# A change to a kernel

A Trainium2 kernel in raw Bass. Each change is traced through the code before it is run; then its result is given, and at the end why.

## The inputs

From the reference program:

~~~python
D_MODEL = 1024
BATCH = 1
SEQ = 128
DEPTH = 2
DEC_BATCH = 1
DEC_SEQ = 512
PAST_LEN = 128
GRID_W = 64
CHUNK = 128
N_MIXERS = 2
N_A = (DEPTH + 1) // 2
N_B = DEPTH // 2
A_HEADS = 4
A_DV = D_MODEL // A_HEADS
A_DK = A_DV // 2
A_IN = 2 * A_HEADS * A_DK + 2 * A_HEADS * A_DV + 4 * A_HEADS
A_FBIAS_LO = 3.0
A_FBIAS_HI = 6.0
B_HEADS = 8
B_DK = D_MODEL // B_HEADS
B_DV = 2 * D_MODEL // B_HEADS
B_IN = 2 * B_HEADS * B_DK + 2 * B_HEADS * B_DV
B_DECAY_BASE = 5.0
ROPE_BASE = 10000.0
D_FF = ((8 * D_MODEL // 3 + 127) // 128) * 128
CONV_W = 3
EPS = 1e-6
kernel_name = 'hybrid_mlstm_retention_diffusion_step'
F32 = jnp.float32
_drawn_inputs = setup_inputs
def setup_inputs(seed: int = 0) -> dict:
    key = jax.random.key(seed)
    ks = jax.random.split(key, 32)
    nrm = lambda k, shape, s: jax.random.normal(k, shape, F32) * s
    f_bias = jnp.linspace(A_FBIAS_LO, A_FBIAS_HI, A_HEADS, dtype=F32)
    b_gate = nrm(ks[10], (N_A, 4, A_HEADS), 0.1)
    b_gate = b_gate.at[:, 1].add(f_bias).at[:, 3].add(f_bias)
    decay = B_DECAY_BASE + jnp.arange(B_HEADS, dtype=F32) + nrm(ks[14], (N_B, 2, B_HEADS), 0.1)
    return {
        'x_prompt': nrm(ks[0], (BATCH, SEQ, D_MODEL), 1.0),
        'x_sample': nrm(ks[1], (DEC_BATCH, DEC_SEQ, D_MODEL), 1.0),
        'state_mlstm_C': nrm(ks[2], (DEC_BATCH, N_A, 2, A_HEADS, A_DK, A_DV), 0.5),
        'state_mlstm_n': nrm(ks[3], (DEC_BATCH, N_A, 2, A_HEADS, A_DK), 0.5),
        'state_mlstm_m': nrm(ks[4], (DEC_BATCH, N_A, 2, A_HEADS), 1.0),
        'state_ret_S': nrm(ks[5], (DEC_BATCH, N_B, 2, B_HEADS, B_DK, B_DV), 1.0),
        'c': nrm(ks[6], (DEC_BATCH, D_MODEL), 1.0),
        'c_ctx': nrm(ks[7], (D_MODEL,), 1.0),
        'norm_gain': 1.0 + nrm(ks[8], (DEPTH, 4, D_MODEL), 0.02),
        'ada_w': nrm(ks[9], (DEPTH, D_MODEL, 6 * D_MODEL), 0.5 * D_MODEL ** -0.5),
        'ada_b': nrm(ks[11], (DEPTH, 6 * D_MODEL), 0.1),
        'ml_w_in': nrm(ks[12], (N_A, D_MODEL, A_IN), D_MODEL ** -0.5),
        'ml_b_gate': b_gate,
        'ml_norm': 1.0 + nrm(ks[13], (N_A, A_HEADS, A_DV), 0.02),
        'ml_w_out': nrm(ks[15], (N_A, A_HEADS * A_DV, D_MODEL), (A_HEADS * A_DV) ** -0.5),
        'ret_w_in': nrm(ks[16], (N_B, D_MODEL, B_IN), D_MODEL ** -0.5),
        'ret_decay': decay,
        'ret_norm': 1.0 + nrm(ks[17], (N_B, B_HEADS, B_DV), 0.02),
        'ret_w_out': nrm(ks[18], (N_B, B_HEADS * B_DV, D_MODEL), (B_HEADS * B_DV) ** -0.5),
        'ffn_w_up': nrm(ks[19], (DEPTH, D_MODEL, 2 * D_FF), D_MODEL ** -0.5),
        'ffn_conv': nrm(ks[20], (DEPTH, CONV_W, 2 * D_FF), 0.5),
        'ffn_conv_b': nrm(ks[21], (DEPTH, 2 * D_FF), 0.02),
        'ffn_w_down': nrm(ks[22], (DEPTH, D_FF, D_MODEL), D_FF ** -0.5),
    }
def setup_inputs(seed=0):
    import zlib
    import numpy as np
    out = dict(_drawn_inputs(seed))
    spreads = {}
    factors = {'ml_norm': 7.803, 'ret_norm': 8.0, 'ffn_conv_b': 4.188}
    for name, (base, spread) in spreads.items():
        noise = np.random.default_rng([zlib.crc32(name.encode()), seed]).standard_normal(out[name].shape)
        drawn = base * np.exp(spread * noise) if base else spread * noise
        out[name] = __import__('jax').numpy.asarray(drawn.astype(out[name].dtype))
    for name, factor in factors.items():
        out[name] = (out[name] * factor).astype(out[name].dtype)
    return out
~~~

## The kernel

This version passes the check below. Parts that the changes do not touch are left out, as marked.

~~~python
from contextlib import ExitStack, contextmanager
import math
import numpy as np
import concourse.bass as bass
from concourse import mybir
F32 = mybir.dt.float32
F32R = mybir.dt.float32r
ACT = mybir.ActivationFunctionType
ALU = mybir.AluOpType
ds = bass.ds
P = 128
D_MODEL = 1024
KT = D_MODEL // P
PROMPT = 128
SAMPLE = 512
TOK = PROMPT + SAMPLE
# ... lines 17 to 25 left out
DK, DV = 128, 256
EPS = 1e-6
SLOTS = 4
UNIT = 2048
# ... lines 30 to 49 left out
def loop(eng, turns, **per_turn):
    starts = {}
    with eng.Fori(0, turns) as i:
# ... lines 53 to 56 left out
    for name, (tally, per) in per_turn.items():
        assert tally.n - starts[name] == per, (name, tally.n - starts[name], per)
        tally.n = starts[name] + per * turns
        tally.turn = None
def hybrid_step(nc, x_prompt, x_sample, st_C, st_n, st_m, st_S, c_lat, c_ctx, norm_gain, ada_w, ada_b,
# ... lines 62 to 64 left out
    with ExitStack() as ctx:
        def sb(name, shape, stack=ctx, dt=F32):
            return stack.enter_context(nc.sbuf_tensor(name, shape, dt))
        def sem(name):
            return ctx.enter_context(nc.semaphore(name))
# ... lines 70 to 78 left out
        sqsum = sb("sqsum", [P, TOK])
        tok_rstd = sb("tok_rstd", [P, CH])
        diag = sb("diag", [P, CH, P])
# ... lines 82 to 90 left out
        row_mem = sb("row_mem", [P, 3, D_MODEL])
# ... lines 92 to 97 left out
        w_high_both = sb("w_high", [P, 2, UNIT], dt=F32R)
# ... lines 99 to 101 left out
        for pair, stack in (((0, 1), ctx), ((2, 3), mixer)):
            with ExitStack() as place:
                ring += [sb(f"ring{s}", [P, UNIT], place) for s in pair]
            low_both = sb(f"ring_low{pair[0]}", [P, 2, UNIT], stack, F32R)
# ... lines 106 to 112 left out
        h_units = hT[:, :, :].rearrange("p a t -> p (a t)").rearrange("p (n m) -> p n m", m=UNIT)
        h_units_high = hT_low[:, :, :].rearrange("p a t -> p (a t)").rearrange("p (n m) -> p n m", m=UNIT)
        xflat = xT[:, :, :].rearrange("p k t -> p (k t)")
        y_tok = xflat.rearrange("p (c m) -> p c m", m=D_MODEL)
        x_tok = uT[:, :, :].rearrange("p k t -> p (k t)").rearrange("p (c m) -> p c m", m=D_MODEL)
        vt_n, kz_n, qz_n = CH * 2 * (DV + 1), CH * DK, (CH - 1) * P
        vt = xflat[:, 0:vt_n].rearrange("p (c h v) -> p c h v", c=CH, h=2)
        kzf, kzb = (xflat[:, vt_n + d * kz_n:vt_n + (d + 1) * kz_n].rearrange("p (c k) -> p c k", k=DK) for d in range(2))
        qz_at = vt_n + 2 * kz_n
        qzf, qzb = (xflat[:, qz_at + d * qz_n:qz_at + (d + 1) * qz_n].rearrange("p (c l) -> p c l", l=P) for d in range(2))
# ... lines 123 to 128 left out
        mlc = hT[:, 8:10, :].rearrange("p a t -> p (a t)")
        wg = hT[:, 10:12, :].rearrange("p a t -> p (a t)")[:, 0:KT * 128].rearrange("p (k b r) -> p k b r", k=KT, b=2)
        rone, rt = hT[0:64, 12, :], hT[0:64, 13, :]
        winter = hT[:, 10:12, :].rearrange("p a t -> p (a t)")[:, 0:2 * (CH - 1) * P].rearrange(
            "p (d c l) -> p d c l", d=2, l=P)
        Cout = hT[:, 12, 0:2 * (DV + 1)].rearrange("p (d v) -> p d v", d=2)
        W = hT[:, 14:16, :].rearrange("p d (c l) -> p d c l", l=P)
        rA = rt
        gbias = sb("gbias", [P, 1], ml_mem)
        m0col = sb("m0col", [64, 1], ml_mem)
        ri = sb("ri", [64, TOK], ml_mem)
        rf = sb("rf", [64, TOK], ml_mem)
        rM = sb("rM", [64, TOK + 1], ml_mem)
        bcol = sb("bcol", [P, CH, 64], ml_mem)
        eqcol = sb("eqcol", [P, CH, 64], ml_mem)
        bound = sb("bound", [P, 2, 4, CH], ml_mem)
        wsdec = sb("wsdec", [P, 2, 2, CH], ml_mem)
        Cst = sb("Cst", [P, 2, 4, DV + 1], ml_mem)
        dn = sb("dn", [P, 2], ml_mem)
        ml_mem.close()
        ret_mem = ExitStack()
        rope = hT[:, 14:16, :].rearrange("p a t -> p (a t)")[:, 0:2 * SAMPLE]
        Dm = ada_mem[:, :, :].rearrange("p s m -> p (s m)").rearrange("p (h l) -> p h l", l=P)
        Pm = diag
        Sout = sqsum[:, 0:2 * DV].rearrange("p (d v) -> p d v", d=2)
        zcol = sb("zcol", [P, 2, B_HEADS], ret_mem)
        cdcol = sb("cdcol", [P, 2, B_HEADS], ret_mem)
        XI = sb("XI", [P, 2, B_HEADS, P], ret_mem)
        Sst = sb("Sst", [P, 2, 4, DV], ret_mem)
        swapped = Sst[:, :, :, :].rearrange("p d s v -> p (d s v)").rearrange("p (q t) -> p q t", t=SAMPLE)
        ret_mem.close()
        turn_mem = ExitStack()
        sb("turn_hole", [P, 4 * B_HEADS], turn_mem)
        turn, turn_low = [], []
        for s in range(2):
            with ExitStack() as place:
                turn.append(sb(f"turn{s}", [P, UNIT], place))
            turn_low.append(sb(f"turn_low{s}", [P, UNIT], turn_mem, F32R))
        turn_mem.close()
        mixer.close()
        start_mem = (turn[0], turn[1], ring[1], ring[2], ring[3])
        START_AT = (0, 1, 2, 3, 4, 0, 1, 3)
        scale_bias = pre_a[:, 1, :, 0]
        ffn_mem = ExitStack()
        w_low = [sb(f"w_low{s}", [P, UNIT], ffn_mem, F32R) for s in range(2)]
        act_high = sb("act_high", [P, max(HALVES), TOK], ffn_mem, F32R)
        act_low = sb("act_low", [P, max(HALVES), TOK], ffn_mem, F32R)
        conv = sq
        square_dump = (sq[:, 0, 0:512], sq[:, 1, 0:512])
        post_rows = ((sqsum[:, 0:512], diag[:, 0:4, :].rearrange("p c l -> p (c l)")),
                     (row_mem[:, 0, 0:512], row_mem[:, 0, 512:1024]))
        pre_rows = (row_mem[:, 1, :], row_mem[:, 2, :])
        gap_places = (y_tok[:, 0:4, WIDE:2 * WIDE], y_tok[:, 0:4, 0:WIDE])
        lead_high_ml = [act[:, 4:8, :].rearrange("p a t -> p (a t)")[:, 0:UNIT] for act in (act_high, act_low)]
        lead_high_ret = [hT_low[:, k:k + 4, :].rearrange("p a t -> p (a t)")[:, 0:UNIT] for k in (0, 4)]
        end_scaled = [ring[c // 4][:, c % 4 * 512:(c % 4 + 1) * 512] for c in range(CH)]
        ffn_mem.close()
        io_mem = ExitStack()
        for s in range(2, SLOTS):
            sb(f"ring_hole{s}", [P, UNIT], io_mem)
        rows = sb("rows", [P, 5, P], io_mem)
        xin = sb("xin", [P, CH, D_MODEL], io_mem)
        io_mem.close()
        krt = hT[:, 0, :]
        early_at = hT[:, 0:8, :].rearrange("p a t -> p (a t)")
# ... lines 194 to 200 stand in the diff
        ATf = AT[:, :, :].rearrange("p b n -> p (b n)")
        def chunks(bank):
            return ATf[:, bank * 512:bank * 512 + TOK].rearrange("p (c l) -> p c l", l=P)
        rstd = ATf[:, 1024:1024 + TOK]
        SPARE_BANKS = (PJ[:, 0, 1, :], PJ[:, 1, 0, :], PJ[:, 1, 1, :])
        FFN_BANKS = (AT[:, 0, :], AT[:, 1, :], AT[:, 2, :], AT[:, 3, :], PJ[:, 0, 0, :])
        END_BANKS = (AT[:, 0, :], AT[:, 2, :], PJ[:, 1, 0, :], PJ[:, 0, 1, :], PJ[:, 1, 1, :])
        PART_BANKS = ((FFN_BANKS, SPARE_BANKS[1:] + (AT[:, 0, :], AT[:, 1, :], AT[:, 2, :])), (FFN_BANKS, END_BANKS))
        FIRST_BANKS = ((PJ[:, 0, 0, :], PJ[:, 0, 1, :], PJ[:, 1, 0, :], PJ[:, 1, 1, :], AT[:, 3, :]),
                       (PJ[:, 0, 0, :],) + END_BANKS[1:])
        OUT_BANKS = ((PJ[:, 0, 0, :], PJ[:, 0, 1, :], PJ[:, 1, 0, :], PJ[:, 1, 1, :], AT[:, 3, :]), END_BANKS)
        TURN_BANKS = (AT[:, 1, :], AT[:, 3, :])
        ADA_BANKS = ((AT[:, 1, :], AT[:, 0, :]),) * 3 + ((AT[:, 0, :],) * 2, (PJ[:, 0, 1, :],) * 2, (AT[:, 1, :], AT[:, 0, :]))
        ring_full = [sem(f"ring_full{s}") for s in range(SLOTS)]
        made = [sem(f"made{s}") for s in range(SLOTS)]
        turned = sem("turned")
        pj_free = [sem("pj_free0"), sem("pj_free1")]
        const_in, rows_in, rows_zero, silu_zero = sem("const_in"), sem("rows_in"), sem("rows_zero"), sem("silu_zero")
        x_in, x_squared = [sem(f"x_in{c}") for c in range(CH)], sem("x_squared")
        start_full, start_made = [sem(f"start_full{n}") for n in range(5)], sem("start_made")
# ... lines 221 to 227 stand in the diff
        prod_ready, ada_done, mod_ready = sem("prod_ready"), sem("ada_done"), sem("mod_ready")
        diag_ready, rstd_full = sem("diag_ready"), sem("rstd_full")
        out_by_vector = sem("out_by_vector")
        silu_ready, out_by_scalar = sem("silu_ready"), sem("out_by_scalar")
        std_ready = sem("std_ready")
        lead_taps, led_out = sem("lead_taps"), sem("led_out")
        hth_ready, htl_ready = sem("hth_ready"), sem("htl_ready")
        scaled_ready, u_ready = sem("scaled_ready"), sem("u_ready")
        conv_begun, gelu_ready, act_ready = sem("conv_begun"), sem("gelu_ready"), sem("act_ready")
        rope_ready, swap_in = sem("rope_ready"), sem("swap_in")
        score_full, p_ready, kz_ready, qz_ready = sem("score_full"), sem("p_ready"), sem("kz_ready"), sem("qz_ready")
        state_in, ds_full, st_ready, state_out = sem("state_in"), sem("ds_full"), sem("st_ready"), sem("state_out")
        ret_state_in = sem("ret_state_in")
        o_full, o_free, var_ready, hstd_ready = sem("o_full"), sem("o_free"), sem("var_ready"), sem("hstd_ready")
        hn_ready, ht_full, h_ready = sem("hn_ready"), sem("ht_full"), sem("h_ready")
        ml_in, ml_zero, rowf_ready, rowe_ready, rowb_ready = (sem("ml_in"), sem("ml_zero"), sem("rowf_ready"),
                                                              sem("rowe_ready"), sem("rowb_ready"))
        rowT_full, bc_full, arg_ready, exp_ready, bcol_ready = (sem("rowT_full"), sem("bc_full"), sem("arg_ready"),
                                                                sem("exp_ready"), sem("bcol_ready"))
        ret_in, ret_arg, ret_exp = sem("ret_in"), sem("ret_arg"), sem("ret_exp")
        out_staged, out_done, m_out = sem("out_staged"), sem("out_done"), sem("m_out")
        x_saved, x_back = sem("x_saved"), sem("x_back")
        run_done, bank_read = sem("run_done"), sem("bank_read")
        out0_full = [sem("out0_full0"), sem("out0_full1")]
        factor_ready, row_out, row_in = sem("factor_ready"), sem("row_out"), sem("row_in")
        y_squared, y_std, t_ready, end_out = sem("y_squared"), sem("y_std"), sem("t_ready"), sem("end_out")
        x_new, x_std, xs_ready, xs_turned = sem("x_new"), sem("x_std"), sem("xs_ready"), sem("xs_turned")
        uh_tok, ul_tok = sem("uh_tok"), sem("ul_tok")
        dve_own, act_own = sem("dve_own"), sem("act_own")
        GROUPS = [A_HEADS // 2, B_HEADS // 2]
        HK = [A_HEADS * DK, B_HEADS * DK]
        HV = [A_HEADS * DV, B_HEADS * DV]
        w_in = [ml_w_in, ret_w_in]
        w_out = [ml_w_out, ret_w_out]
        OUT0_HIGH = (h_units_high[:, 4, :], h_units_high[:, 3, :])
        OUT0_ORDER = (4, 5, 6, 7, 0, 1, 2, 3)
        EVACS_BEFORE_ML = 3
        EVACS_BEFORE_RET = EVACS_BEFORE_ML + 7 * GROUPS[0] + FT - 2
        PARTS = [(0, 0), (0, 16), (0, 32), (1, 0), (1, 16), (1, 32)]
        P_START, P_EARLY, P_OUT, P_GAP, P_TURN = 0, (1, 2), 3, 4, 5
        GAP_N = 2 * KT + KT
        GAP_AT = {0: (0, 1), 3: (2, 3), 6: (4, 5), 9: (6, 7)}
        OUT_STEPS = {0: 1, 2: 2, 3: 3, 5: 4, 6: 5, 8: 6, 9: 7}
        OUT1_SLOT = (2, 3, 0, 1, 2, 3)
        OUT1_UNITS = 8
        TURN_N = GAP_N + KT
        OUT1_N = TURN_N + KT - len(OUT1_SLOT)
        GROUP = ((0, PROMPT), (PROMPT, TOK))
        def late_full(n):
            return n // 2 + 1 - KT // 2
        FFN = (("up", HALVES[0] // 2, 0), ("down", KT // 2, 0), ("up", HALVES[1] // 2, HALVES[0]),
               ("down", KT // 2, HALVES[0]))
        LAST_UNITS = (((0, 0, 4), (0, 4, 4), (0, 8, 2), (1, 0, 4), (1, 4, 4), (1, 8, 2)),
                      ((0, 0, 4), (0, 4, 4), (0, 8, 4), (1, 4, 4), (1, 0, 4), (1, 8, 4)))
        LAST_RUNS = ((0, 0), (0, 1), (1, 0), (1, 1), (0, 2), (1, 2), (0, 3), (1, 3), (0, 4), (1, 4))
        TURN_BEHIND = {(0, 3): 0, (0, 4): 1, (1, 4): 2}
        END_STEPS = (("y", 0), ("x", 0), ("y", 1), ("s", 0), ("x", 1), ("y", 2), ("s", 1), ("u", 0), ("x", 2), ("y", 3),
                     ("s", 2), ("u", 1), ("x", 3), ("y", 4), ("s", 3), ("u", 2), ("x", 4), ("s", 4), ("u", 3), ("u", 4))
        NEXT = ((0, 24), (1, 0), (1, 24))
        RUNS_AT = (0, 15, 70, 105, 160)
        READ_AT = (0, 10, 30, 40)
        ROWS_IN = (96, 192, 288, 352)
        PART_RUNS = CH * len(LAST_UNITS[0])
        LEAD = 2 * P
        block = ctx.enter_context(nc.Block())
        @block.sync
        def _(sp):
            uses = [Tally() for _ in range(SLOTS)]
            def load(slot, src, k, width, outputs):
                if uses[slot].turn is not None or uses[slot].n > 0:
                    sp.wait_ge(made[slot], uses[slot].now())
                dst = ring[slot][:, 0:k * width].rearrange("p (k m) -> p k m", k=k)
                sp.dma_start(dst, src.rearrange("(k p) m -> p k m", p=P)).then_inc(ring_full[slot], 16)
                uses[slot].add(outputs)
            def per(*outputs):
                return {f"s{s}": (uses[s], n) for s, n in enumerate(outputs)}
            splits = [Tally(), Tally()]
            def load_ffn(slot, n, first, up):
                dst = ring[slot][:, :].rearrange("p (b k m) -> p b k m", k=KT, b=2)
                for b in range(2):
                    sp.dma_start(dst[:, b, :, :], up[:, ds(n * P + (first * P + b * D_FF), P)].rearrange(
                        "(k p) m -> p k m", p=P)).then_inc(ring_full[slot], 16)
            def ada_unit(part, k):
                layer, first = PARTS[part]
                return ada_w[layer, k * P:(k + 1) * P, first * P:first * P + UNIT]
            def load_ada(part, k, slot):
                if uses[slot].n > 0:
                    sp.wait_ge(made[slot], uses[slot].now())
                sp.dma_start(ring[slot][:, :], ada_unit(part, k)).then_inc(ring_full[slot], 16)
                uses[slot].add()
            def load_early(n):
                if n >= EARLY:
                    sp.wait_ge(early_made[n % 2], (n - EARLY) // 2 + 1)
                rows_of, places = ada_unit(P_EARLY[n // KT], n % KT), early[n % EARLY]
# ... lines 322 to 328 stand in the diff
            def load_gap(k):
                n = GAP_N + k
                if k < 2:
                    sp.wait_ge(xs_turned, 2 * CH)
                sp.wait_ge(early_made[n % 2], n // 2)
                sp.dma_start(gap_places[n % 2], ada_unit(P_GAP, k).rearrange("p (c m) -> p c m", m=WIDE)
                             ).then_inc(early_full[n % 2], 16)
            def load_turn(k):
                n = TURN_N + k
                sp.wait_ge(early_made[n % 2], n // 2)
                sp.dma_start(turn[n % 2][:, :], ada_unit(P_TURN, k)).then_inc(early_full[n % 2], 16)
            def load_out1(u):
                nh, k0 = u // 4, u % 4 * 4
                src = w_out[1][0, k0 * P:(k0 + 4) * P, nh * WIDE:(nh + 1) * WIDE]
                if u < len(OUT1_SLOT):
                    if u >= 4:
                        sp.wait_ge(run_done, RUNS_AT[2] + CH * (u - 3))
                    load(OUT1_SLOT[u], src, 4, WIDE, 0)
                else:
                    n = OUT1_N + u
                    sp.wait_ge(early_made[n % 2], n // 2)
                    sp.dma_start(turn[n % 2][:, :].rearrange("p (k m) -> p k m", m=WIDE),
                                 src.rearrange("(k p) m -> p k m", p=P)).then_inc(early_full[n % 2], 16)
            sp.wait_ge(rows_zero, 1)
            sp.dma_start(rows[0:96, 1, :], ada_b.rearrange("l (t m) -> (l t) m", m=P)).then_inc(rows_in, 16)
            cr = ffn_conv.rearrange("l w (t m) -> (l w t) m", m=P)
            sp.dma_start(rows[:, 2, :], cr[0:P, :]).then_inc(rows_in, 16)
            sp.dma_start(rows[:, 3, :], cr[P:2 * P, :]).then_inc(rows_in, 16)
            sp.dma_start(rows[0:8, 4, :], cr[2 * P:264, :]).then_inc(rows_in, 16)
            sp.dma_start(rows[8:96, 4, :], ffn_conv_b.rearrange("l (t m) -> (l t) m", m=P)).then_inc(rows_in, 16)
            sp.dma_start(xin[:, 0, :], x_prompt[0]).then_inc(x_in[0], 16)
            for c in range(1, CH):
                sp.dma_start(xin[:, c, :], x_sample[0, (c - 1) * P:c * P, :]).then_inc(x_in[c], 16)
            def load_start(c):
                n = START_AT[c]
                for b in range(2):
                    sp.dma_start(start_mem[n][:, b * D_MODEL:(b + 1) * D_MODEL].rearrange("p (k m) -> p k m", m=P),
                                 ada_w[0, :, (b * KT + c) * P:(b * KT + c + 1) * P].rearrange("(k p) m -> p k m", p=P)
                                 ).then_inc(start_full[n], 16)
            load_start(0)
            load(0, w_in[0][0, :, 0:256], KT, 256, 2)
            for c in range(1, 5):
                load_start(c)
            for c, before in ((5, 0), (6, 1), (7, 3)):
                sp.wait_ge(start_made, before + 1)
                load_start(c)
            for layer in range(DEPTH):
                hk, hv, w = HK[layer], HV[layer], w_in[layer]
                def load_qk(g):
                    load(0, w[0, :, ds(g * 256, 256)], KT, 256, 2)
                    load(1, w[0, :, ds(g * 256 + hk, 256)], KT, 256, 2)
                def load_v(g):
                    load(2, w[0, :, ds(g * 512 + 2 * hk, 256)], KT, 256, CH)
                    load(3, w[0, :, ds(g * 512 + (2 * hk + 256), 256)], KT, 256, 1)
                def load_gates(g):
                    load(0, w[0, :, ds(g * 512 + (2 * hk + hv), 256)], KT, 256, 2)
                    load(1, w[0, :, ds(g * 512 + (2 * hk + hv + 256), 256)], KT, 256, 2)
                def start_up(s):
                    if layer == 0:
                        sp.wait_ge(made[s], uses[s].now())
                    else:
                        sp.wait_ge(run_done, RUNS_AT[2] + CH * (3 + s))
                    load_ffn(s, s, 0, ffn_w_up[layer])
                if layer == 0:
                    load(1, w[0, :, hk:hk + 256], KT, 256, 2)
# ... lines 394 to 469 left out
                for kind, turns, first in FFN:
# ... lines 471 to 487 left out
                    with loop(sp, turns - start, sp0=(splits[0], 1), sp1=(splits[1], 1)) as i:
# ... lines 489 to 504 left out
        def _(pool):
# ... lines 506 to 521 left out
                y = y_tok[:, c, nh * WIDE:(nh + 1) * WIDE]
                out = end_scaled[c] if gap == 3 and nh == 1 else y
                if gap == 3 and nh == 1:
                    pool.wait_ge(bank_read, READ_AT[3] + 15 + c + 1)
                else:
                    pool.wait_ge(y_squared, 10 * gap + CH * nh + c + 1)
                pool.tensor_tensor(out, y, post_rows[min(c, 1)][nh], ALU.mult).then_inc(t_ready, 1)
            pool.memset(rows[:, :, :], 0.0).then_inc(rows_zero, 1)
            pool.memset(silu_c[:, :], 0.0).then_inc(silu_zero, 1)
            with nc.allow_non_contiguous_dma(reason="sixteen decay exponents to every partition"):
                pool.dma_start(dcy[:, 0, :], ret_decay.rearrange("a d h -> a (d h)").to_broadcast(
                    [P, 16])).then_inc(ret_in, 16)
            def save_x(c):
                pool.wait_ge(x_new, CH + c + 1)
                pool.dma_start(saved_rows[:, c, :], x_tok[:, c, :]).then_inc(x_saved, 16)
            saved_rows = x_saved_dram.rearrange("p k t -> p (k t)").rearrange("p (c m) -> p c m", m=D_MODEL)
            for layer in range(DEPTH):
                if layer == 0:
                    pool.memset(wg[:, :, :, :], 0.0).then_inc(ml_zero, 1)
                    pool.memset(gbias[:, :], 0.0).then_inc(ml_zero, 1)
                    pool.memset(m0col[:, :], 0.0).then_inc(ml_zero, 1)
                    pool.memset(rone[:, :], 1.0).then_inc(ml_zero, 1)
                    pool.wait_ge(ml_zero, 4)
                    with nc.allow_non_contiguous_dma(reason="a few gate columns and biases"):
                        gw = ml_w_in[0, :, 2 * HK[0] + 2 * HV[0]:].rearrange("(k p) m -> p k m", p=P)
                        for d in range(2):
                            for kind in range(2):
                                s = (2 * d + kind) * A_HEADS
                                pool.dma_start(wg[:, :, kind, 32 * d:32 * d + A_HEADS],
                                               gw[:, :, s:s + A_HEADS]).then_inc(ml_in, 16)
                                at = 64 * kind + 32 * d
                                pool.dma_start(gbias[at:at + A_HEADS, 0:1],
                                               ml_b_gate[0, 2 * d + kind, :].unsqueeze(1)).then_inc(ml_in, 16)
                            pool.dma_start(m0col[32 * d:32 * d + A_HEADS, :],
                                           st_m[0, 0, d, :].unsqueeze(1)).then_inc(ml_in, 16)
                    for c in range(KT):
                        pool.wait_ge(start_mod, c + 1)
                        pool.wait_ge(scaled_ready, c + 1)
                        for grp, (lo, hi) in enumerate(GROUP):
                            ins = pool.tensor_scalar(uT[:, c, lo:hi], x_norm[:, c, lo:hi], pre_a[:, 0, c, grp:grp + 1],
                                                     mod[:, 0, c, grp:grp + 1], ALU.mult, ALU.add)
                        ins.then_inc(u_ready, 1)
                    pool.wait_ge(turned, CH + 1)
                    pool.wait_ge(x_squared, CH)
                    pool.dma_start(mlc[:, :], k_ml).then_inc(mlc_in, 16)
                    pool.wait_ge(scaled_ready, KT)
                    pool.memset(vt[:, :, :, DV:DV + 1], 1.0).then_inc(ml_zero, 1)
                    def ml_head(h):
                        hd.add()
                        if h > 0:
                            pool.wait_ge(hn_ready, hd.now(1))
                        for d in range(2):
                            pool.dma_start(Cst[:, d, 0, 0:DV], st_C[0, 0, d, h]).then_inc(state_in, 16)
                            with nc.allow_non_contiguous_dma(reason="normaliser state, one number a partition"):
                                pool.dma_start(Cst[:, d, 0, DV:DV + 1],
                                               st_n[0, 0, d, h, :].unsqueeze(1)).then_inc(state_in, 16)
                        pool.wait_ge(exp_ready, h + 1)
                        for d in range(2):
                            pool.tensor_tensor(qz[d][:, :, :].rearrange("p c l -> p (c l)"), qk[:, h % 2, PROMPT:TOK],
                                               winter[:, d, :, :].rearrange("p c l -> p (c l)"),
                                               ALU.mult).then_inc(qz_ready, 1)
                    pool.wait_ge(rowb_ready, 2)
                    with nc.allow_non_contiguous_dma(reason="one number a partition"):
                        for d in range(2):
                            pool.dma_start(new_m[0, 0, d, :].unsqueeze(1), m0col[32 * d:32 * d + A_HEADS, :]
# ... lines 587 to 598 stand in the diff
                else:
                    pool.wait_ge(run_done, RUNS_AT[2])
                    pool.dma_start(krt, k_ret[:, 0:TOK]).then_inc(ret_in, 16)
                    pool.dma_start(rope[:, :], k_ret[:, TOK:TOK + 2 * SAMPLE]).then_inc(ret_in, 16)
                    pool.wait_ge(xs_turned, 4 * CH)
                    pool.memset(vt[:, :, :, DV:DV + 1], 1.0).then_inc(ml_zero, 1)
                    pool.wait_ge(ret_exp, 3)
                    ropn = Tally()
                    with loop(pool, GROUPS[1], ropn=(ropn, 1), hd=(hd, 2)) as g:
                        pool.wait_ge(rope_ready, ropn.add())
                        for hh in range(2):
                            pool.wait_ge(hn_ready, hd.add() - 1)
                            for d in range(2):
                                pool.tensor_tensor(
                                    qz[d][:, :, :], qk[:, hh, PROMPT:TOK].rearrange("p (c l) -> p c l", l=P),
                                    XI[:, d, ds(g * 2 + hh, 1), :].to_broadcast([P, CH - 1, P]),
                                    ALU.mult).then_inc(qz_ready, 1)
                if layer == 0:
                    pool.wait_ge(bank_read, READ_AT[1])
                    read_post(1)
                    pool.wait_ge(factor_ready, 4)
                    write_rows(1, 1, pre_a[:, 0, :, :])
                    pool.wait_ge(row_out, 128)
                    pool.wait_ge(xs_ready, CH)
                    read_pre(1)
                    pool.wait_ge(factor_ready, 5)
                    write_rows(2, 0, post_a[:, 0, :, :])
                    pool.wait_ge(row_in, ROWS_IN[1])
                    for c in range(CH):
                        post_product(1, 0, c)
                    post_product(1, 1, 0)
                    for c in range(CH):
                        if c + 1 < CH:
                            post_product(1, 1, c + 1)
                        save_x(c)
                else:
                    pool.wait_ge(state_out, 64 * A_HEADS + 32 * B_HEADS)
                    pool.wait_ge(o_full, CH * A_HEADS + B_HEADS)
                    pool.wait_ge(row_out, 160)
                    read_post(2)
                    pool.wait_ge(factor_ready, 7)
                    write_rows(2, 1, pre_a[:, 1, :, :])
                    pool.wait_ge(row_out, 192)
                    read_pre(2)
                    write_rows(3, 0, post_a[:, 1, :, :])
                    pool.wait_ge(row_out, 224)
                    pool.wait_ge(bank_read, READ_AT[3])
                    read_post(3)
                    pool.wait_ge(row_in, ROWS_IN[3])
                    for nh in range(2):
                        for c in range(CH):
                            post_product(3, nh, c)
        @block.scalar
        def _(a):
            pjn = Tally()
            free, actn, own = [Tally(), Tally()], Tally(), Tally()
            gaten, hd, turnn, prodn = Tally(), Tally(), Tally(), Tally()
            outs = [Tally() for _ in range(SLOTS)]
            landed = [Tally() for _ in range(SLOTS)]
            adan = Tally()
            def link(ins):
                ins.then_inc(act_own, 1)
                a.wait_ge(act_own, own.add())
            def high_lead(s, dst, dmas):
                a.wait_ge(ring_full[s], landed[s].add(dmas) * 16)
# ... lines 664 to 700 left out
            def high_weights(s, wide=UNIT, back=0):
# ... lines 702 to 704 left out
            def high_out1(u):
# ... lines 706 to 709 left out
                else:
                    src = turn[u % 2]
                    a.wait_ge(early_full[u % 2], 16 * late_full(OUT1_N + u))
# ... lines 713 to 798 left out
            for layer in range(DEPTH):
# ... lines 800 to 994 left out
                def up_pair(t, tile, s_in, led=False, early=False, wide=UNIT):
# ... lines 996 to 1040 left out
                def last_down(part):
# ... lines 1042 to 1044 left out
                    for n in range(len(units)):
                        if part == 0 and layer == 0 and n == 2:
                            ada_row_out(P_GAP)
                        if part == 0 or n + 2 < len(units):
                            a.wait_ge(run_done, runs + CH * (n + 1))
                            high_weights(n % 2, units[n + 2][2] * WIDE if n + 2 < len(units) else UNIT)
# ... lines 1051 to 1063 left out
                for kind, turns, first in FFN:
# ... lines 1065 to 1067 left out
                    if kind == "up":
# ... lines 1069 to 1073 left out
                        with loop(a, turns - led - narrow, **tallies, act=(actn, 2), prod=(prodn, 2)) as i:
                            for j in range(2):
                                up_pair(i * 2 + (first + 2 * led + j), i * 2 + (2 * led + j), j)
                        if narrow:
                            for j in range(2):
                                tile = 2 * (turns - 1) + j
# ... lines 1080 to 1083 left out
        def _(v):
# ... lines 1085 to 1101 left out
            def first_rstd():
                v.wait_ge(std_ready, 1)
                link(v.reciprocal(tok_rstd[:, :], tok_rstd[:, :]))
                v.tensor_tensor(diag[:, :, :], ident.unsqueeze(1).to_broadcast([P, CH, P]),
# ... lines 1106 to 1159 left out
            def low_weights(s, wide=UNIT):
# ... lines 1161 to 1215 left out
            for layer in range(DEPTH):
# ... lines 1217 to 1537 left out
                def up_pair(t, tile, slot, led=False, early=False, wide=UNIT):
# ... lines 1539 to 1550 left out
                def last_down(part):
# ... lines 1552 to 1554 left out
                    for n, (nh, k0, nk) in enumerate(units):
# ... lines 1556 to 1569 left out
                        if part == 0 or n + 2 < len(units):
                            low_weights(n % 2, units[n + 2][2] * WIDE if n + 2 < len(units) else UNIT)
# ... lines 1572 to 1583 left out
                for kind, turns, first in FFN:
                    if kind == "up":
                        for s in range(2):
                            outs[s].add(2 * turns)
# ... lines 1588 to 1592 left out
                        with loop(v, turns - led - narrow, own=(own, 4), pjn=(pjn, 4), cv=(cvn, 4), ge=(gen, 2),
                                  f0=(free[0], 2), f1=(free[1], 2), h0=(highs[0], 1), h1=(highs[1], 1)) as i:
                            for j in range(2):
                                up_pair(i * 2 + (first + 2 * led + j), i * 2 + (2 * led + j), j)
                        if narrow:
                            for j in range(2):
                                tile = 2 * (turns - 1) + j
                                up_pair(first + tile, tile, j)
                    else:
                        last_down(int(first > 0))
        @block.tensor
        def _(pe):
            full = [Tally() for _ in range(SLOTS)]
            pjn, free = Tally(), [Tally(), Tally()]
            hrn, splits = Tally(), [Tally(), Tally()]
            scn, stc, qzn, hnn, ron = (Tally() for _ in range(5))
            def per(*uses):
                return {f"s{s}": (full[s], n) for s, n in enumerate(uses)}
            def unit(slot, dmas=1):
                full[slot].add(dmas)
                pe.wait_ge(ring_full[slot], full[slot].now() * 16)
            def pj_slot():
                s = pjn.n % 2
                pjn.add()
                pe.wait_ge(pj_free[s], free[s].now())
                free[s].add()
                return s
            def first_rstd():
                pe.wait_ge(diag_ready, 1)
                d = diag[:, :, :].rearrange("p c t -> p (c t)")
                pe.matmul(rstd[:, 0:512], ones, d[:, 0:512], start=True, stop=True)
                pe.matmul(rstd[:, 512:TOK], ones, d[:, 512:TOK], start=True, stop=True).then_inc(rstd_full, 1)
            pe.wait_ge(const_in, 16)
            pe.wait_ge(rows_in, 160)
            s = pj_slot()
            for n in range(5):
                ins = pe.transpose(PJ[:, s, n // 4, (n % 4) * P:(n % 4 + 1) * P], rows[:, n, :], ident)
            ins.then_inc(turned, 1)
            def silu(k):
                return silu_c[:, 0:32] if k == 0 else silu_c[:, 30 + 2 * k:32 + 2 * k]
            def start_step(c):
                n = START_AT[c]
                pe.wait_ge(start_full[n], 32 * (1 + START_AT[:c].count(n)))
                rows_at = start_mem[n][:, :].rearrange("p (b k m) -> p k b m", b=2, m=P)
                for odd in range(2):
                    for j in range(4):
                        k = 2 * j + odd
                        w = 32 if k == 0 else 2
                        ins = pe.matmul(AT[32 * j:32 * j + w, c % 2, 0:2 * P], silu(k), rows_at[:, k, :, :],
                                        start=(odd == 0), stop=(odd == 1))
                ins.then_inc(start_made, 1)
            def start_turn(c):
                if c < KT - 1:
                    pe.wait_ge(start_row, c + 1)
                else:
                    pe.wait_ge(ada_row, 1)
                for b in range(2):
                    at = 2 * P + 4 * c + 2 * b
                    ins = pe.matmul(AT[:, c % 2, at:at + 2], ada_mem[:, c % 4, b * P:(b + 1) * P], add_rows, start=True, stop=True)
                ins.then_inc(start_turned if c < KT - 1 else ada_done, 1)
            def ada_out(part, j, k):
                return ADA_BANKS[part][0][32 * j:32 * j + (32 if k == 0 else 2), :]
            def early_step(n, part, k):
                if k == 0:
                    pe.wait_ge(ada_row, part)
                if n < 2 * KT:
                    places, turns = early[n % EARLY], n // EARLY + 1
# ... lines 1660 to 1666 stand in the diff
                    pe.wait_ge(early_full[n % 2], 16 * late_full(n))
                wide = UNIT // len(places)
                for j in range(4):
                    rows_at = places[j * 512 // wide]
                    at = j * 512 % wide
                    ins = pe.matmul(ada_out(part, j, k), silu(k), rows_at[:, at:at + 512],
                                    start=(k == 0), stop=(k == KT - 1))
                ins.then_inc(early_made[n % 2], 1)
            def ada_turn(part):
                pe.wait_ge(ada_row, part + 1)
                pe.wait_ge(mod_ready, part)
                for t in range(4):
                    ins = pe.transpose(ADA_BANKS[part][1][:, t * P:(t + 1) * P], ada_rows[:, t * P:(t + 1) * P], ident)
                ins.then_inc(ada_done, 1)
            def project_split(weights_high, weights_low, kts, at, step, high, low, s, source_ready=None):
                for k in range(kts):
                    if source_ready:
                        split, before = source_ready
                        pe.wait_ge(split, before + k + 1)
                    for n, (w, x) in enumerate(((weights_high, high), (weights_high, low), (weights_low, high))):
                        for b in range(2):
                            ins = pe.matmul(PJ[:, s, b, 0:HALF], w[:, at + k * step:at + k * step + P],
                                            x[:, k, b * HALF:(b + 1) * HALF],
                                            start=(k == 0 and n == 0), stop=(k == kts - 1 and n == 2))
                return ins
            def chunk_run(high, low, of_high, of_low, k0, nk, c, bank, first, last):
                for k in range(nk):
                    at = slice(k * WIDE, (k + 1) * WIDE)
                    for n, (x, w) in enumerate(((of_high, high), (of_high, low), (of_low, high))):
                        ins = pe.matmul(bank, x[:, k0 + k, c * P:(c + 1) * P], w[:, at],
                                        start=(first and k == 0 and n == 0), stop=(last and k == nk - 1 and n == 2))
                return ins
            def turn_scaled(gap, c):
                pe.wait_ge(xs_ready, CH * gap + c + 1)
                for h in range(2):
                    if c == 0:
                        pe.wait_ge(bank_read, READ_AT[gap] + (14 if gap == 1 else 5))
                        if gap % 2 == 0:
                            pe.wait_ge(y_squared, 10 * gap + CH)
                    else:
                        pe.wait_ge(ul_tok, 10 * gap + 2 * c - 1 + h)
                    for k in range(4 * h, 4 * h + 4):
                        ins = pe.transpose(TURN_BANKS[h][:, (k % 4) * P:(k % 4 + 1) * P], y_tok[:, c, k * P:(k + 1) * P], ident)
                    ins.then_inc(xs_turned, 1)
            def last_runs(gap, run):
                for n, (i, c) in enumerate(LAST_RUNS):
                    ins = run(i, c)
                    if i == 1:
                        ins.then_inc(run_done, 1)
                    if gap == 0 and n in OUT_STEPS:
                        early_step(2 * KT + OUT_STEPS[n], P_OUT, OUT_STEPS[n])
                    if gap < 3 and (i, c) in TURN_BEHIND:
                        turn_scaled(gap, TURN_BEHIND[i, c])
            def lead_tokens(gap, highs, lows, ats, step):
                read = READ_AT[gap] + (10 if gap == 1 else 0)
                slots = [pj_slot(), pj_slot()]
                outs = [PJ[:, slots[0], :, :], PJ[:, slots[1], :, :], AT[:, 0:2, :], AT[:, 2:4, :]]
                def products(m, b, ks=range(KT)):
                    w_of = (highs[m // 2], lows[m // 2])
                    lo, hi = ((0, LEAD), (LEAD, TOK))[b]
                    for k in ks:
                        if b == 1 and m == 0 and k % 4 == 0:
                            pe.wait_ge(ul_tok, 10 * gap + 9 + k // 4)
                        at = ats[m % 2] + k * step
                        for n, (w, x) in enumerate(((w_of[0], u_high), (w_of[0], u_low), (w_of[1], u_high))):
                            ins = pe.matmul(outs[m][:, b, 0:hi - lo], w[:, at:at + P], x[:, k, lo:hi],
# ... lines 1733 to 1785 left out
            for layer in range(DEPTH):
# ... lines 1787 to 2132 left out
                for kind, turns, first in FFN:
# ... lines 2134 to 2143 left out
                    with loop(pe, turns - begun, pjn=(pjn, 2 * out_per), f0=(free[0], out_per), f1=(free[1], out_per),
# ... lines 2145 to 2199 left out
~~~

## The check

Each version is built for the chip and then run in the instruction-level simulator with its race detector on. The run must end, and the outputs must be finite and agree with the reference within bounds. A version can fail by a data race, a semaphore race, a deadlock, NaN or inf, wrong values, a read of memory that it has not written, or a refusal by the build. The simulator fills memory that was never written with NaN and refuses most reads of bytes that still belong to an earlier tile. The race detector takes semaphore waits and drains, with what follows from them, as order. Queue order serves between TensorE's matmuls and transposes, except in the row-tile case below; on another engine it does not order a compute instruction's write after an earlier compute instruction's read, whatever the distance. It also counts as data races, when nothing orders them, two engines on one PSUM bank and 32-partition quadrant, reads included; two matmuls from different row tiles of one tiling mode into one bank and quadrant; and two Pool instructions in which different Q7 cores both read or both write the same 16 partitions, the cores being counted from each operand's start partition. A wait on an engine's compute instruction covers its earlier compute instructions. Most reads of SBUF or PSUM bytes last written under another tensor's name are refused, padding included.

## Change 1, to the kernel above

~~~diff
--- before.py
+++ after.py
@@ -194,7 +194,10 @@
         early_end = hT[:, 14:16, :].rearrange("p a t -> p (a t)")
         early = ((early_at[:, 0:UNIT],), (early_at[:, UNIT:2 * UNIT],),
                  (early_at[:, 2 * UNIT:2 * UNIT + UNIT // 2], early_end[:, 0:UNIT // 2]),
-                 (xflat[:, vt_n:vt_n + UNIT],))
+                 (xflat[:, vt_n:vt_n + UNIT],),
+                 (row_mem[:, 0:2, :].rearrange("p s m -> p (s m)"),),
+                 (row_mem[:, 2, 0:UNIT // 4], row_mem[:, 2, UNIT // 4:UNIT // 2], sqsum[:, 0:UNIT // 4],
+                  diag[:, 0:4, :].rearrange("p c l -> p (c l)")))
         EARLY = len(early)
         PJ = ctx.enter_context(nc.psum_tensor("PJ", [P, 2, 2, 512], F32))
         AT = ctx.enter_context(nc.psum_tensor("AT", [P, 4, 512], F32))
@@ -221,7 +224,7 @@
         start_row, start_turned, start_mod = sem("start_row"), sem("start_turned"), sem("start_mod")
         sums_zero = sem("sums_zero")
         early_full, early_made = [sem("early_full0"), sem("early_full1")], [sem("early_made0"), sem("early_made1")]
-        early_more = [sem("early_more0"), sem("early_more1")]
+        early_more = [sem("early_more0"), sem("early_more1"), sem("early_more2"), sem("early_more3")]
         gates_in, mlc_in = sem("gates_in"), sem("mlc_in")
         h_split, l_split = [sem("h_split0"), sem("h_split1")], [sem("l_split0"), sem("l_split1")]
         uh_ready, ul_ready, acth_ready, ada_row = sem("uh_ready"), sem("ul_ready"), sem("acth_ready"), sem("ada_row")
@@ -322,7 +325,7 @@
                 wide = UNIT // len(places)
                 for i, place in enumerate(places):
                     sp.dma_start(place, rows_of[:, i * wide:(i + 1) * wide]
-                                 ).then_inc(early_full[n % EARLY] if n % EARLY < 2 else early_more[n % 2], 16)
+                                 ).then_inc(early_full[n % EARLY] if n % EARLY < 2 else early_more[n % EARLY - 2], 16)
             def load_late(n, part, k):
                 sp.wait_ge(early_made[n % 2], n // 2)
                 sp.dma_start(h_units[:, n % 2, :], ada_unit(part, k)).then_inc(early_full[n % 2], 16)
@@ -587,12 +590,12 @@
                                            ).then_inc(m_out, 16)
                     for h in range(A_HEADS):
                         ml_head(h)
-                        if h == 0:
+                        if h == 1:
                             pool.wait_ge(factor_ready, 3)
                             write_rows(0, 0, post_a[:, 0, :, :])
                             write_rows(0, 1, pre_a[:, 1, :, :])
                             write_rows(1, 0, post_a[:, 1, :, :])
-                        if h == 1:
+                        if h == 2:
                             pool.wait_ge(row_out, 96)
                             read_post(0)
                             read_pre(0)
@@ -1660,7 +1663,7 @@
                     if n % EARLY < 2:
                         pe.wait_ge(early_full[n % EARLY], 16 * turns)
                     else:
-                        pe.wait_ge(early_more[n % 2], 16 * len(places) * turns)
+                        pe.wait_ge(early_more[n % EARLY - 2], 16 * len(places) * turns)
                 else:
                     places = ((h_units[:, n % 2, :],) if n < GAP_N else
                               [gap_places[n % 2][:, j, :] for j in range(4)] if n < TURN_N else (turn[n % 2],))
~~~

### Trace

1. Hunks in order.
 - `early` grows from four places to six. The fifth is `row_mem[:, 0:2, :]`. The sixth has four parts, in `row_mem[:, 2, ...]`, `sqsum[:, 0:512]` and `diag[:, 0:4, :]`. `EARLY = len(early)` goes from 4 to 6.
 - `early_more` grows from two semaphores to four.
 - `load_early` increments `early_more[n % EARLY - 2]` in place of `early_more[n % 2]`.
 - On Pool, the three `write_rows` calls (two for gap 0, one for gap 1) move from after `ml_head(0)` to after `ml_head(1)`, and `read_post(0)`, `read_pre(0)` move from after head 1 to after head 2.
 - The TensorE wait in `early_step` uses `early_more[n % EARLY - 2]`.

2. Shapes of the new places. In `load_early`, `wide = UNIT // len(places)`. The fifth place has one part of 2 x 1024 = 2048 floats, which is `UNIT`. The sixth has four parts, so `wide` is 512. `row_mem[:, 2, 0:512]`, `row_mem[:, 2, 512:1024]`, `sqsum[:, 0:512]` (of 640) and four blocks of 128 in `diag` are each 512. In `early_step`, `rows_at = places[j * 512 // wide]` gives parts 0, 1, 2, 3 with `at` = 0. For the fifth place `wide` is 2048 and `at` is 0, 512, 1024, 1536. All slices are in bounds and are legal fp32 SBUF operands for TensorE. No SBUF is added, only two semaphores.

3. Slot reuse among the early loads. `P_EARLY` = (1, 2) and KT = 8, so n runs 0 to 15. A load with n >= 6 waits `early_made[n % 2] >= (n - EARLY) // 2 + 1`.
 - n = 6: `early_made[0] >= 1`, met by step 0, the earlier user of place 0.
 - n = 11: `early_made[1] >= 3`, met by steps 1, 3, 5.
 - n = 15: `early_made[1] >= 5`, met by steps 1, 3, 5, 7, 9; step 9 is the earlier user of place 3.
 EARLY is still even, so the parity of n and n - EARLY agrees and reuse is guarded.

4. Fill counts among the early steps. `turns = n // EARLY + 1`.
 - Place 0: n = 0, 6, 12 wait `early_full[0]` >= 16, 32, 48, with one DMA each.
 - Place 2: n = 2, 8, 14 have two DMAs each into `early_more[0]`, giving 32, 64, 96 against `16 * 2 * turns`.
 - Place 5: n = 5, 11 have four DMAs each into `early_more[3]`, giving 64, 128.
 Each wait asks for the full total of its place, and the reuse wait keeps the next load of that place out until its step has run. The Trainium skill's DMA page says only the full increment of 16 means that the data landed; these totals respect that.

5. Do the later users of `early_full` still agree with the number of early loads? `load_late(n, ...)` ends in `.then_inc(early_full[n % 2], 16)`, and `early_step` for n >= 16 does `pe.wait_ge(early_full[n % 2], 16 * late_full(n))`. `late_full` returns `n // 2 + 1 - KT // 2`, that is n // 2 - 3, and no hunk touches it.
 Before the change, with EARLY = 4, `early_full[0]` received n = 0, 4, 8, 12, which is four fills. Late load 16 was the fifth, and `late_full(16)` = 8 + 1 - 4 = 5. The constant fitted.
 After the change `early_full[0]` receives only n = 0, 6, 12, and `early_full[1]` only n = 1, 7, 13: three fills each, 48. The other loads go to `early_more`.

6. Running the first late steps. `GAP_N` = 24 and `early_step` branches at 2 * KT = 16, so late loads are n = 16 to 23.
 - Load 16 waits `early_made[0] >= 8`, met by steps 0 to 14 of even n. It brings `early_full[0]` to 64.
 - Step 16 waits `early_full[0] >= 16 * 5` = 80.
 - The next load onto `early_full[0]` is n = 18, and `load_late(18)` first does `sp.wait_ge(early_made[0], 9)`.
 - The ninth increment of `early_made[0]` is the end of step 16.
 Step 16 thus needs load 18, and load 18 needs step 16. Odd n is the same: `early_full[1]` stands at 64 after load 17, step 17 wants 80, and load 19 wants `early_made[1] >= 9`, which needs step 17.

7. Could another increment fill the gap? Printed increments on `early_full` are those of `load_early`, `load_late`, `load_gap`, `load_turn` and the tail of `load_out1`. The last three wait `early_made[n % 2] >= n // 2` with n of at least 24, so at least 12, which is beyond 8. None can arrive earlier. The call that issues step 16 is among the left-out lines, but step 17 is printed: `if gap == 0 and n in OUT_STEPS: early_step(2 * KT + OUT_STEPS[n], P_OUT, OUT_STEPS[n])`, with `OUT_STEPS[0]` = 1. TensorE therefore certainly stops there or earlier. Scalar's `high_out1` uses the same `late_full`, but lies later.

8. The new bytes. Loads 4 and 5 are below `EARLY` and carry no wait of their own, while `first_rstd` on TensorE reads all of `diag`. Whether SP has waited past those reads depends on the left-out lines 394 to 469, where the loads are issued. This stays open and supports no finding.

9. The Pool move. `read_post(0)` and `read_pre(0)` target the `post_rows` and `pre_rows` names, which cover the new places. Their last early users are steps 10 and 11. Pool waits `factor_ready >= 3` before its writes and `row_out >= 96` before the reads back, and the move makes them later, so the direction is safe. What raises `factor_ready` is left out. `ml_head(1)` waits only on `hn_ready` and `exp_ready`, and no printed line ties those to the moved block.

10. Weighing. The possible overlap on `diag` rests on unseen lines. The count fault is closed by printed lines on every schedule: three early fills for each parity where `late_full` assumes four. The forecast is that TensorE stays at the first late step, at 64 against 80, SP stays at the load two numbers later, and the run never ends.

Verdict before the run: it deadlocks (chance of passing: 3 in 100).

### Result

The version deadlocked.

~~~text
DeadlockException: Deadlock detected!
simulate(): machine quiescent with 21 timeline(s) still parked — deadlock:
  Core 0: PE waits for SP, SP waits for PE.
  The program has branches, so an instruction said to be still to come may never run.
  Core 0: PE is stuck at I-6960 (Matmult, kernel.py:1675): early_full0 (Sem131) is 64 and must be >= 80. SP I-163 (DMACopy, kernel.py:331) would add 16, but SP is stuck at it; 11 more instructions would add to it.
  Core 0: SP is stuck at I-163 (DMACopy, kernel.py:331): early_made0 (Sem133) is 8 and must be >= 9. PE I-6963 (Matmult, kernel.py:1675) would add 1, but comes 3 instructions after I-6960, where PE is stuck; 11 more instructions would add to it.
  Core 0: DVE is stuck at I-3292 (EventSemaphore, just before kernel.py:1117): run_done (Sem203) is 10 and must be >= 11. PE I-7010 (Matmult, kernel.py:1699) would add 1, but comes 46 instructions after I-6960, where PE is stuck; 149 more instructions would add to it.
  Core 0: ACT is stuck at I-1217 (EventSemaphore, just before kernel.py:672): run_done (Sem203) is 10 and must be >= 11. PE I-7010 (Matmult, kernel.py:1699) would add 1, but comes 46 instructions after I-6960, where PE is stuck; 149 more
~~~

## Trying a fix

Steps 5 and 6 found this: PE at I-6960 sees `early_full0` at 64, not 80, while SP at I-163 sees `early_made0` at 8, not 9. `late_full` still assumes `KT // 2` early fills; it must count three, for all its callers.

~~~diff
--- before.py
+++ after.py
@@ -278,5 +278,5 @@
         GROUP = ((0, PROMPT), (PROMPT, TOK))
         def late_full(n):
-            return n // 2 + 1 - KT // 2
+            return n // 2 + 1 - KT + len(range(n % 2, 2 * KT, EARLY))
         FFN = (("up", HALVES[0] // 2, 0), ("down", KT // 2, 0), ("up", HALVES[1] // 2, HALVES[0]),
                ("down", KT // 2, HALVES[0]))
~~~

The range counts 0, 6, 12 or 1, 7, 13, so steps 16 and 17 wait for 4 fills, 64, which their own loads supply; each later load adds one to both sides. Gap, turn and `high_out1` waits follow from the same function. The deadlock may have hidden another count in left-out lines. The early steps all ran, so passing is likelier. Chance of passing: 80 in 100.

The patched version passed the check.

The pass confirms that three early fills per `early_full` semaphore is the right count for every wait built on `late_full`, and no second fault showed in the simulator (the patched version was not run on a chip). The patch cures the fault: it adds no order, gives up nothing of the change, and follows `EARLY` if the ring grows again. The Pool move was not tested alone.

## Why change 1 failed

A wait deadlocks when the increment it still lacks is ordered behind that same wait; the rule follows from the code. Before the change, four places gave each `early_full` semaphore `KT // 2` early fills, so the constant in `late_full` fitted. A chip would hang too (not run): the Trainium skill's page on debugging hangs names unsatisfiable semaphore waits as a cause.

The trace in hindsight. The forecast was right, for the reported cause. Steps 5 and 6 decided it. Step 7 rightly ruled out the later users of `early_full`, whose loads wait for at least 12. Step 8 left open whether load 5 may overwrite `diag` early (load 4 goes to `row_mem` alone), because the lines that issue it are left out. Step 9 likewise rested on the unseen source of `factor_ready`. The patched version keeps those places and the Pool move and passes, which settles both doubts for the check, though not for the chip.

To carry over. When a ring of buffers changes its number of places and its fills are spread over semaphores by `n % EARLY`, recount every later wait on those semaphores, including a helper such as `late_full` that no hunk touches but that has the old fill count built in.
